# A change to a kernel

A Trainium2 kernel in Tile for eight cores. Each change is traced through the code before it is run; then its result is given, and at the end why.

## The inputs

From the reference program:

~~~python
D_MODEL = 1024
BATCH = 1
SEQ = 256
DEPTH = 1
N_MEM = 256
EPS = 1e-6
NEG = -1e30
ROPE_THETA = 10000.0
MOBA_HEADS = 8
MOBA_HD = 64
MOBA_WIDTH = MOBA_HEADS * MOBA_HD
MOBA_BLOCK = 256
MOBA_TOPK = 3
Q_CHUNK = 128
GMLP_GROUPS = 8
GMLP_GD = 64
GMLP_WIDTH = GMLP_GROUPS * GMLP_GD
GMLP_CHUNK = 128
N_BRANCH = 2
IN_COLS = 3 * MOBA_WIDTH + 2 * GMLP_WIDTH + N_BRANCH * D_MODEL
XA_HEADS = 4
XA_HD = 128
XA_WIDTH = XA_HEADS * XA_HD
PEER_HEADS = 8
PEER_NKEYS = 128
PEER_N = PEER_NKEYS * PEER_NKEYS
PEER_DQ = 256
PEER_TOPK = 16
PEER_TOK_CHUNK = 128
kernel_name = "moba_gmlp_gated_peer_hybrid"
_drawn_inputs = setup_float32
def setup_float32(seed: int = 0) -> dict:
    key = jax.random.key(0)
    ks = jax.random.split(key, 24)
    def nrm(k, shape, scale):
        return jax.random.normal(k, shape, jnp.float32) * scale
    def gain(k, shape):
        return 1.0 + 0.01 * jax.random.normal(k, shape, jnp.float32)
    return {
        "x": nrm(ks[0], (BATCH, SEQ, D_MODEL), 1.0),
        "mem": nrm(ks[1], (BATCH, N_MEM, D_MODEL), 1.0),
        "norm_mix_g": gain(ks[2], (DEPTH, D_MODEL)),
        "w_in": nrm(ks[3], (DEPTH, D_MODEL, IN_COLS), D_MODEL ** -0.5),
        "moba_w_proj": nrm(ks[4], (DEPTH, MOBA_WIDTH, D_MODEL), MOBA_WIDTH ** -0.5),
        "gmlp_norm_g": gain(ks[5], (DEPTH, GMLP_WIDTH)),
        "gmlp_w_s": nrm(ks[6], (DEPTH, GMLP_GROUPS, GMLP_CHUNK, GMLP_CHUNK), GMLP_CHUNK ** -0.5),
        "gmlp_b_s": 1.0 + 0.1 * jax.random.normal(ks[7], (DEPTH, GMLP_GROUPS, GMLP_CHUNK), jnp.float32),
        "gmlp_w_proj": nrm(ks[8], (DEPTH, GMLP_WIDTH, D_MODEL), GMLP_WIDTH ** -0.5),
        "w_out": nrm(ks[9], (DEPTH, D_MODEL, D_MODEL), D_MODEL ** -0.5),
        "norm_xa_g": gain(ks[10], (DEPTH, D_MODEL)),
        "norm_mem_g": gain(ks[11], (DEPTH, D_MODEL)),
        "xa_w_q": nrm(ks[12], (DEPTH, D_MODEL, XA_WIDTH), D_MODEL ** -0.5),
        "xa_w_kv": nrm(ks[13], (DEPTH, D_MODEL, 2 * XA_WIDTH), D_MODEL ** -0.5),
        "xa_w_o": nrm(ks[14], (DEPTH, XA_WIDTH, D_MODEL), XA_WIDTH ** -0.5),
        "norm_ffn_g": gain(ks[15], (DEPTH, D_MODEL)),
        "peer_w_q": nrm(ks[16], (DEPTH, D_MODEL, PEER_HEADS * PEER_DQ), D_MODEL ** -0.5),
        "peer_subkeys": nrm(ks[17], (DEPTH, PEER_HEADS, 2, PEER_NKEYS, PEER_DQ // 2), (PEER_DQ // 2) ** -0.5),
        "peer_w_down": nrm(ks[18], (DEPTH, PEER_N, D_MODEL), D_MODEL ** -0.5),
        "peer_w_up": nrm(ks[19], (DEPTH, PEER_N, D_MODEL), 0.3),
        "final_g": gain(ks[20], (D_MODEL,)),
    }
def setup_float32(seed=0):
    import zlib
    import numpy as np
    out = dict(_drawn_inputs(seed))
    spreads = {}
    factors = {'norm_mix_g': 4.807,
     'gmlp_norm_g': 7.836,
     'norm_xa_g': 8.0,
     'norm_mem_g': 8.0,
     'norm_ffn_g': 32.4,
     'final_g': 34.772}
    for name, (base, spread) in spreads.items():
        noise = np.random.default_rng([zlib.crc32(name.encode()), seed]).standard_normal(out[name].shape)
        drawn = base * np.exp(spread * noise) if base else spread * noise
        out[name] = __import__('jax').numpy.asarray(drawn.astype(out[name].dtype))
    for name, factor in factors.items():
        out[name] = (out[name] * factor).astype(out[name].dtype)
    return out
def setup_inputs():
    return {k: jnp.asarray(v).astype(jnp.bfloat16) for k, v in setup_float32(0).items()}
~~~

## The kernel

This version passes the check below. Parts that the changes do not touch are left out, as marked.

~~~python
import numpy as np
import concourse.bass as bass
from concourse import mybir
BF = mybir.dt.bfloat16
F16 = mybir.dt.float16
F32 = mybir.dt.float32
I32 = mybir.dt.int32
ALU = mybir.AluOpType
ACT = mybir.ActivationFunctionType
AX = mybir.AxisListType
# ... lines 11 to 18 stand in the diff
        "gmlp_w_s": (None, C8, None, None),
        "gmlp_b_s": (None, C8, None),
        "xa_w_kv": (None, None, C8),
        "peer_w_q": (None, None, C8),
        "peer_subkeys": (None, C8, None, None, None),
        "peer_w_down": (None, C8, None),
        "peer_w_up": (None, C8, None),
    }
def kernel(tc, ins, outs):
    nc = tc.nc
    V, S, G, T, Y = nc.vector, nc.scalar, nc.gpsimd, nc.tensor, nc.sync
    pool_cm = tc.sbuf_pool(name="sb", bufs=1)
    ps_cm = tc.psum_pool(name="ps", bufs=8)
    pool = pool_cm.__enter__()
    psp = ps_cm.__enter__()
    wd_cm = tc.sbuf_pool(name="wd", bufs=WDB)
    wdp = wd_cm.__enter__()
    pa_cm = tc.sbuf_pool(name="early", bufs=1)
    early = pa_cm.__enter__()
    late = [None]
    def sb(shape, dt, name, tag=None):
        p = late[0] or early
        return p.tile(shape, dt, name=name, tag=tag or name)
    def keep(shape, dt, name):
        return pool.tile(shape, dt, name=name, tag=name)
    def ps(shape, dt, name):
        return psp.tile(shape, dt, name=name, tag="b")
# ... lines 46 to 56 stand in the diff
    import ml_dtypes
    bfn = ml_dtypes.bfloat16
    eye = np.eye(128, dtype=np.float32)
    tri = np.tril(np.ones((128, 128), np.float32))
    neg = np.where(tri > 0, 0.0, -1e30).astype(np.float32)
    maskn = np.zeros((128, 2, 256), np.float32)
# ... lines 63 to 68 left out
    c_eye = const(eye.astype(bfn), "c_eye")
# ... lines 70 to 72 left out
    code = np.concatenate([(np.arange(8)[:, None] * 16 + np.arange(8)[None, :]).ravel(),
                           np.arange(8, 16), np.arange(8, 16) * 16])
# ... lines 75 to 77 left out
    eyeb = keep([128, 128], BF, "eyeb")
    eyeh = keep([128, 128], F16, "eyeh")
    cf = keep([128, 256], F32, "cf")
    cst = cf[:, 0:128].rearrange("p (j a c) -> p j a c", j=2, a=2)
    eyef = cf[:, 128:256]
    onesf = keep([128, 128], F32, "onesf")
    mhalf = keep([128, 32], F32, "mhalf")
    cb = sb([128, 640], BF, "cb")
# ... lines 86 to 92 stand in the diff
        if gate is not None:
            after(i, gate)
        queue.append(i)
        return i
    x_sb = sb([128, 2, 1024], BF, "x_sb")
# ... lines 98 to 110 stand in the diff
            in_=ins["w_in"][0][:, bass.ds(pid_y * 64 + 512 * g, 64)].rearrange("(k p) c -> p k c", p=128),
        )
    for g in (3, 4, 0, 1, 2):
# ... lines 114 to 133 stand in the diff
    xaq = sb([128, 8, 512], BF, "xaq")
    xao = sb([128, 4, 1024], BF, "xao")
    pq = keep([128, 8, 256], BF, "pq")
    sk = keep([128, 2, 128], BF, "sk")
    wpv = [ins[n][0].rearrange("(r f) n -> f r n", f=64) for n in ("moba_w_proj", "gmlp_w_proj")]
    for i in range(2):
        for b in range(2):
            for r in range(2):
# ... lines 142 to 147 stand in the diff
    xaqv = ins["xa_w_q"][0].rearrange("(k p) n -> p k n", p=128)
    for i in range(4):
        ld(xaq[:, 2 * i:2 * i + 2], xaqv[:, 2 * i:2 * i + 2])
    xaov = ins["xa_w_o"][0].rearrange("(k p) n -> p k n", p=128)
# ... lines 152 to 158 stand in the diff
        t = wdp.tile([128, 1024], BF, name=f"wd{j}", tag="wd")
# ... lines 160 to 168 stand in the diff
    tps = []
    def fold_T(n):
        for _ in range(n):
            j = wd_done[0]
            if j == 16:
                return
            wd_done[0] = j + 1
            tp = ps([128, 8, 128], BF, f"wdtp{j}")
            for k in range(8):
                T.transpose(tp[:, k, :], wd_t[j][:, 128 * k:128 * k + 128], eyeb[:])
            tps.append((j, tp))
            if j + WDB < 16:
                load_wd(j + WDB)
    def fold_C(n, copy):
        for _ in range(n):
            if tps:
# ... lines 185 to 197 stand in the diff
            T.matmul(p[:], dmy[:, 0:128], dmy[:], start=True, stop=True)
# ... lines 199 to 261 stand in the diff
        t = sb([128, 128], F32, f"gug{j}")
        S.activation(t[:], pg[j][:], ACT.Gelu_apprx_tanh, scale=rx[:, j:j + 1])
# ... lines 264 to 296 stand in the diff
        V.tensor_tensor(ta[:], q4, csr[j][:, 0:1, :].to_broadcast([128, 4, 32]), ALU.mult)
        V.tensor_tensor(tb[:], q4, csr[j][:, 1:2, :].to_broadcast([128, 4, 32]), ALU.mult)
        qk = sb([128, 2, 2, 32], F32, f"qk{j}")
        ta4 = ta[:].rearrange("p (q h) c -> p q h c", h=2)
# ... lines 301 to 336 stand in the diff
        V.tensor_scalar(nms[:], nm[:], 0.125, None, ALU.mult)
        p16 = sb([128, 256], F16, f"p16{j}")
# ... lines 339 to 346 stand in the diff
        for i in range(j + 1):
            T.transpose(ptp[:, i, :], p16[:, 128 * i:128 * i + 128], eyeh[:])
        pT = sb([128, 2, 128], F16, f"pT{j}")
        V.tensor_copy(pT[:, :j + 1], ptp[:, :j + 1])
        pTs.append(pT)
    def attend_a(j):
# ... lines 353 to 484 stand in the diff
                    lo = 64 * b
# ... lines 486 to 528 stand in the diff
    xg2 = sb([128, 8, 32], F32, "xg2")
    h2 = sb([128, 8, 2, 32], BF, "h2")
    sq2 = sb([128, 8, 32], F32, "sq2")
    for hf in range(2):
        s_ = slice(4 * hf, 4 * hf + 4)
        V.tensor_tensor(x1T[:, s_], x1p[1][:, s_], x1t[:, s_], ALU.add)
        V.tensor_tensor(xg2[:, s_], x1T[:, s_],
                        gT[:, 4 * hf:4 + 4 * hf].unsqueeze(2).to_broadcast([128, 4, 32]), ALU.mult)
        S.copy(h2[:, s_, 0, :], xg2[:, s_])
        S.activation(sq2[:, s_], x1T[:, s_], ACT.Square)
    for hf in range(2):
        s_ = slice(4 * hf, 4 * hf + 4)
        V.tensor_tensor(h2[:, s_, 1, :], xg2[:, s_], h2[:, s_, 0, :], ALU.subtract)
    def rms_cols(sq, name):
        p = ps([32, 1], F32, name + "_p")
        for k in range(8):
            T.matmul(p[:], sq[:, k, :], onesf[:, 0:1], start=k == 0, stop=k == 7)
        return p
    def rsqrt_cols(p, name):
        r = rsqrt_small(p[:], 1, 1024, name, parts=32)
        dg = sb([32, 32], F32, name + "_dg")
        V.tensor_scalar(dg[:], eyef[0:32, 0:32], r[:], None, ALU.mult)
        o = ps([128, 32], F32, name + "_o")
        T.matmul(o[:], onesf[0:32, :], dg[:], start=True, stop=True)
        return o
    st2 = rms_cols(sq2, "st2")
    q2p = ps([128, 4, 32], F32, "q2p")
    for h in range(4):
        if h == 3:
            r2 = rsqrt_cols(st2, "st2")
            r2s = sb([128, 32], F32, "r2s")
            V.tensor_copy(r2s[:], r2[:])
        for k in range(8):
# ... lines 562 to 584 stand in the diff
    nms2 = sb([128, 1], F32, "nms2")
    V.tensor_scalar(nms2[:], nm2[:], SC2, None, ALU.mult)
# ... lines 587 to 593 stand in the diff
    V.tensor_scalar(p2[:], e2[:], rs2[:], None, ALU.mult)
# ... lines 595 to 601 stand in the diff
    for h in range(4):
        for mt in range(2):
# ... lines 604 to 610 stand in the diff
    for hf in range(2):
        s_ = slice(4 * hf, 4 * hf + 4)
        x2p = ps([128, 4, 32], F32, f"x2p{hf}")
        for nb in range(4 * hf, 4 * hf + 4):
            for h in range(4):
                T.matmul(x2p[:, nb - 4 * hf], xao[:, h, 128 * nb:128 * nb + 128], o2T[:, h],
                         start=h == 0, stop=h == 3)
        V.tensor_tensor(x2T[:, s_], x2p[:], x1T[:, s_], ALU.add)
        S.activation(sq3[:, s_], x2T[:, s_], ACT.Square)
# ... lines 620 to 636 stand in the diff
    skp = ps([128, 2, 128], BF, "skp")
    for a in range(2):
# ... lines 639 to 656 stand in the diff
        ld(gfb[:], ins["final_g"][:].partition_broadcast(16))
    gfb = sb([16, 1024], BF, "gfb")
    sps = []
    for tt in range(2):
        q3T = sb([128, 2, 128], F16, f"q3T{tt}")
        for a in range(2):
            qp = ps([128, 128], F32, f"q3p{tt}{a}")
            for k in range(8):
                T.matmul(qp[:], pq[:, k, 128 * a:128 * a + 128], h3k[:, k, :, 16 * tt:16 * tt + 16],
                         start=k == 0, stop=k == 7)
            (S.copy if tt else V.tensor_copy)(q3T[:, a], qp[:])
        sp = ps([128, 2, 128], F32, f"sp{tt}")
        for a in range(2):
            T.matmul(sp[:, a, :], q3T[:, a, :], skT[:, a, :], start=True, stop=True)
        sps.append(sp)
    act = sb([128, 16, 256], BF, "act")
    aps = {}
    def experts(*js):
        for j in js:
            while wd_done[0] <= j:
                fold_T(1)
                fold_C(1, S.copy)
            if j % 2 == 0:
                aps[j // 2] = ps([128, 2, 256], F32, f"ap{j // 2}")
            for k in range(8):
                T.matmul(aps[j // 2][:, j % 2, :], wdT[:, j, k, :], h3k[:, k], start=k == 0, stop=k == 7)
    def gelu(j2):
        S.activation(act[:, 2 * j2:2 * j2 + 2, :], aps[j2][:], ACT.Gelu_apprx_tanh)
# ... lines 685 to 687 left out
    def route():
# ... lines 689 to 692 left out
        for t in two:
            V.scalar_tensor_tensor(se[t][:].bitcast(I32), sps[t][:].bitcast(I32), -128,
                                   cu[:, 0:256].rearrange("p (a n) -> p a n", a=2), ALU.bitwise_and, ALU.bitwise_or)
# ... lines 696 to 703 left out
        for t in two:
            V.tensor_tensor(cd[:, t, 0:64].rearrange("p (a b) -> p a b", a=8),
                            tv[:, t, 0, 0:8].unsqueeze(2).to_broadcast([128, 8, 8]),
                            tv[:, t, 1:2, 0:8].to_broadcast([128, 8, 8]), ALU.add)
        V.tensor_tensor(cd[:, :, 64:72], tv[:, :, 0, 0:1].to_broadcast([128, 2, 8]), tv[:, :, 1, 8:16], ALU.add)
        V.tensor_tensor(cd[:, :, 72:80], tv[:, :, 1, 0:1].to_broadcast([128, 2, 8]), tv[:, :, 0, 8:16], ALU.add)
        ce = sb([128, 2, 80], F32, "ce")
        V.scalar_tensor_tensor(ce[:].bitcast(I32), cd[:].bitcast(I32), -256,
                               cu[:, 256:336].unsqueeze(1).to_broadcast([128, 2, 80]),
                               ALU.bitwise_and, ALU.bitwise_or)
        ti = sb([128, 2, 2, 16], I32, "ti")
        V.tensor_scalar(ti[:], tv[:].bitcast(I32), 127, None, ALU.bitwise_and)
# ... lines 716 to 726 left out
        V.tensor_scalar(ncv[:], cv[:, :, 0], -1.0, None, ALU.mult)
# ... lines 728 to 730 left out
        for t in two:
            S.activation(ew[:, t], cv[:, t], ACT.Exp, bias=ncv[:, t:t + 1], accum_out=es[:, t:t + 1])
        ab = sb([128, 2, 2, 16], I32, "ab")
        V.tensor_scalar(ab[:, :, 0, :], cv[:].bitcast(I32), 4, 15, ALU.logical_shift_right, ALU.bitwise_and)
        V.tensor_scalar(ab[:, :, 1, :], cv[:].bitcast(I32), 15, None, ALU.bitwise_and)
# ... lines 736 to 741 left out
        for t in two:
            s_ = slice(32 * t, 32 * t + 32)
            V.tensor_tensor(eq[:, s_], iota_a[:].unsqueeze(1).to_broadcast([128, 32, 16]),
                            abf[:, s_].unsqueeze(2).to_broadcast([128, 32, 16]), ALU.is_equal)
        V.reciprocal(rw[:], es[:])
        for t in two:
            s_ = slice(32 * t, 32 * t + 32)
            V.tensor_tensor(em[:, 2 * t:2 * t + 2], eq[:, s_].rearrange("p (a k) n -> p a k n", a=2),
                            tif[:, t].unsqueeze(2).to_broadcast([128, 2, 16, 16]), ALU.mult)
        V.tensor_tensor(pay[:, :, 2], ew[:], rw[:].unsqueeze(2).to_broadcast([128, 2, 16]), ALU.mult)
        with nc.allow_low_precision("one term of each sum is not zero"):
# ... lines 753 to 755 left out
    def post(pay):
        pp = ps([96, 128], BF, "pp")
        T.transpose(pp[:], pay[:].rearrange("p u c k -> p (u c k)"), eyeb[:])
        pT = sb([96, 128], BF, "payT")
        V.tensor_copy(pT[:], pp[:])
        with tc.collective(replica_groups=GROUPS, shared_outs=[rT[:]], sems=1) as cc:
            inc = cc.remote_dma_broadcast_einops(
                rT[:].rearrange("p u c t -> p (u c) t"), pT[:], remote_sem=cc.sems[0],
                rearrange="R (c k) (S t) -> S (R k) c t", sizes=dict(k=16, t=16))
            cc.wait_inc(cc.sems[0], inc, acquire=[rT[:]])
# ... lines 766 to 774 left out
    def table(tt, copies):
# ... lines 776 to 783 left out
        with tc.collective(replica_groups=GROUPS, shared_outs=[gr[tt][:]], sems=1) as cc:
            inc = cc.remote_dma_broadcast_einops(
                gr[tt][:], gs[:].rearrange("p s j t -> p s (j t)"), remote_sem=cc.sems[0],
                rearrange="R p S f -> S p R f")
            cc.wait_inc(cc.sems[0], inc, acquire=[gr[tt][:]])
# ... lines 789 to 817 left out
    for tt in range(2):
        ga = sb([128, 16, 8, 16], BF, f"ga{tt}")
        g4 = gr[tt][:].rearrange("p r (j t) -> p j r t", t=16)
        for jq in range(4):
            s_ = slice(4 * jq, 4 * jq + 4)
# ... lines 823 to 825 left out
    for dh in range(2):
# ... lines 827 to 829 left out
        s_ = slice(512 * dh, 512 * dh + 512)
# ... lines 831 to 840 left out
    def swap(tt, dh):
        o_ = yrs[tt][dh]
        with tc.collective(replica_groups=GROUPS, shared_outs=[o_[:]], sems=1) as cc:
            inc = cc.remote_dma_broadcast_einops(
                o_[:], yss[tt][:, 512 * dh:512 * dh + 512], remote_sem=cc.sems[0],
                rearrange="R (S t) f -> S (R t) f", sizes=dict(t=16))
            cc.wait_inc(cc.sems[0], inc, acquire=[o_[:]])
# ... lines 848 to 850 left out
        for dh in range(2):
# ... lines 852 to 867 left out
    def final(tt):
# ... lines 869 to 876 left out
        with tc.collective(replica_groups=GROUPS, shared_outs=[og[tt][:]], sems=1) as cc:
            inc = cc.remote_dma_broadcast_einops(og[tt][:], of[:], remote_sem=cc.sems[0], repeat="R p f -> S p R f")
            cc.wait_inc(cc.sems[0], inc, acquire=[og[tt][:]])
        Y.dma_start(out=ov[tt], in_=og[tt][:])
# ... lines 881 to 901 left out
~~~

## The check

Each version is built for the chip and then run in the instruction-level simulator with its race detector on. The run must end, and the outputs must be finite and agree with the reference within bounds. A version can fail by a data race, a semaphore race, a deadlock, NaN or inf, wrong values, a read of memory that it has not written, or a refusal by the build. The simulator fills memory that was never written with NaN and refuses most reads of bytes that still belong to an earlier tile. Tile gives a tile its slot at its first write; tiles of one tag take their slots in the order in which the code first writes them, while other ready work may be reordered; a deadlock over slots is found when the kernel is built.

## Change 1, to the kernel above

~~~diff
--- before.py
+++ after.py
@@ -11,8 +11,7 @@
 C8 = ("core_a", "core_b", "hbm")
 GROUPS = [list(range(8))]
 EPS = 1e-6
-DEBUG = False
-WDB = 4
+WDB = 11
 def input_shard_spec():
     return {
         "gmlp_norm_g": (None, C8),
@@ -46,11 +45,6 @@
     def after(load, gate):
         tc.add_manual_dep(load.ins, gate.ins.name, mybir.DependencyInfo(
             mybir.DependencyClass.Sync, mybir.DependencyReason.DATA), reason="load order")
-    def dump(name, ap, dt):
-        if not DEBUG:
-            return
-        d = nc.dram_tensor("dbg_" + name, list(ap.shape), dt)
-        Y.dma_start(out=d[tuple(slice(None) for _ in ap.shape)], in_=ap)
     pid_y = Y.partition_id()
     def const(arr, name):
         return nc.inline_tensor(np.ascontiguousarray(arr), name=name)
@@ -86,7 +80,7 @@
     triu = cb[:, 0:128]
     mask = cb[:, 128:640].rearrange("p (j n) -> p j n", j=2)
     queue = []
-    def ld(out, in_, depth=3, gate=None):
+    def ld(out, in_, depth=4, gate=None):
         i = Y.dma_start(out=out, in_=in_)
         if len(queue) >= depth:
             after(i, queue[-depth])
@@ -98,13 +92,12 @@
     xv = ins["x"][0].rearrange("(j p) d -> p j d", p=128)
     for j in range(2):
         Y.dma_start(out=x_sb[:, j], in_=xv[:, j])
-    pid_y = Y.partition_id()
-    S.dma_start(out=eyeb[:], in_=c_eye[:, :])
+    Y.dma_start(out=eyeb[:], in_=c_eye[:, :])
     graw0 = sb([8, 128], BF, "graw0")
-    S.dma_start(out=graw0[:], in_=ins["norm_mix_g"][0].rearrange("(k p) -> k p", p=128))
+    Y.dma_start(out=graw0[:], in_=ins["norm_mix_g"][0].rearrange("(k p) -> k p", p=128))
     graw = sb([32, 128], BF, "graw")
     wA = sb([128, 8, 320], BF, "wA")
-    mem_sb = sb([128, 2, 1024], BF, "mem_sb", tag="x_sb")
+    mem_sb = sb([128, 2, 1024], BF, "mem_sb")
     def load_wA(g):
         Y.dma_start(
             out=wA[:, :, 64 * g:64 * g + 64],
@@ -114,20 +107,19 @@
         load_wA(g)
     Y.dma_start(out=cf[:], in_=c_f[:, :])
     wg = sb([128, 8, 256], BF, "wg")
-    for b in range(2):
-        ld(wg[:, :, 128 * b:128 * b + 128],
-           ins["w_in"][0][:, bass.ds(pid_y * 128 + 2560 + 1024 * b, 128)].rearrange("(k p) c -> p k c", p=128))
-    for i, n in enumerate(("norm_xa_g", "norm_mem_g", "norm_ffn_g")):
+    Y.dma_start(out=wg[:], in_=ins["w_in"][0][:, bass.ds(pid_y * 256 + 2560, 256)].rearrange("(k p) c -> p k c", p=128))
+    for i, n in ((0, "norm_xa_g"), (2, "norm_ffn_g")):
         Y.dma_start(out=graw[8 * i:8 * i + 8, :], in_=ins[n][0].rearrange("(k p) -> k p", p=128))
     Y.dma_start(out=graw[24:25, :], in_=ins["gmlp_b_s"][0])
-    Y.dma_start(out=mem_sb[:], in_=ins["mem"][0].rearrange("(j p) d -> p j d", p=128))
     Y.dma_start(out=cb[:], in_=c_b[:, :])
     ws = sb([128, 128], BF, "ws")
     Y.dma_start(out=ws[:], in_=ins["gmlp_w_s"][0, 0])
     gnb = sb([128, 64], BF, "gnb")
     Y.dma_start(out=gnb[:], in_=ins["gmlp_norm_g"][0].partition_broadcast(128))
+    ld(mem_sb[:], ins["mem"][0].rearrange("(j p) d -> p j d", p=128))
+    gm = sb([128, 8], BF, "gm")
+    Y.dma_start(out=gm[:], in_=ins["norm_mem_g"][0].rearrange("(p k) -> p k", k=8))
     kvw = sb([128, 8, 128], BF, "kvw")
-    ld(kvw[:], ins["xa_w_kv"][0].rearrange("(k p) c -> p k c", p=128))
     xo = sb([32, 1024], BF, "xo")
     wp = sb([128, 8, 1024], BF, "wp")
     wo = sb([128, 8, 1024], BF, "wo")
@@ -142,6 +134,7 @@
                 o_ = (slice(4 * r, 4 * r + 4), slice(512 * i, 512 * i + 512))
                 ld(wp[(slice(64 * b, 64 * b + 64),) + o_], wpv[b][(slice(None),) + o_])
     ld(xo[:], ins["x"][0][bass.ds(pid_y * 32, 32), :])
+    ld(kvw[:], ins["xa_w_kv"][0].rearrange("(p k) c -> p k c", k=8))
     wov = ins["w_out"][0].rearrange("(k p) n -> p k n", p=128)
     for i in range(8):
         ld(wo[:, i], wov[:, i])
@@ -152,7 +145,6 @@
     for i in range(4):
         ld(xao[:, i], xaov[:, i])
     wdT = keep([128, 16, 8, 128], BF, "wdT")
-    wup = [keep([128, 8, 1024], BF, "wup0")]
     wuv = ins["peer_w_up"][0].rearrange("(j p) d -> p j d", p=128)
     wd_t = []
     def load_wd(j, **kw):
@@ -160,9 +152,10 @@
         ld(t[:], ins["peer_w_down"][0][128 * j:128 * j + 128, :], **kw)
         wd_t.append(t)
     for j in range(WDB):
-        load_wd(j)
-    ld(sk[:], ins["peer_subkeys"][0, 0].rearrange("a n d -> n a d"))
-    ld(pq[:], ins["peer_w_q"][0].rearrange("(k p) n -> p k n", p=128))
+        if j == 4:
+            ld(sk[:], ins["peer_subkeys"][0, 0].rearrange("a n d -> n a d"))
+            ld(pq[:], ins["peer_w_q"][0].rearrange("(k p) n -> p k n", p=128))
+        load_wd(j, depth=4 if j < 4 else 3)
     cu = keep([128, 336], I32, "cu")
     ld(cu[:], c_u[:, :])
     wd_done = [0]
@@ -185,13 +178,13 @@
                 j, tp = tps.pop(0)
                 copy(wdT[:, j], tp[:])
     V.memset(onesf[:], 1.0)
+    tdm = sb([128, 1], F32, "tdm")
+    S.activation(tdm[:], onesf[:, 0:1], ACT.Gelu_apprx_tanh)
+    dmy = sb([128, 512], BF, "dmy")
+    V.memset(dmy[:], 0.0)
     V.memset(mhalf[:], -0.5)
     epsc = keep([128, 1], F32, "epsc")
     V.memset(epsc[:], EPS)
-    dmy = sb([128, 512], BF, "dmy")
-    V.memset(dmy[:], 0.0)
-    tdm = sb([128, 1], F32, "tdm")
-    S.activation(tdm[:], onesf[:, 0:1], ACT.Gelu_apprx_tanh)
     def warm(n):
         p = ps([128, 512], F32, "warm")
         for _ in range(n):
@@ -199,63 +192,96 @@
     ms_cm = tc.manual_schedule(engines={mybir.EngineType.PE, mybir.EngineType.Activation, mybir.EngineType.DVE})
     ms_cm.__enter__()
     warm(6)
+    ssr = sb([128, 8, 2], F32, "ssr")
+    sgr = sb([128, 8, 64], F32, "sgr")
+    ozr = sb([128, 8, 32], F16, "ozr")
+    kvr = sb([128, 8, 512], F16, "kvr")
+    h3r = keep([128, 8, 256], F16, "h3r")
+    cc_cm = tc.collective(replica_groups=GROUPS, shared_outs=[t[:] for t in (ssr, sgr, ozr, kvr, h3r)], sems=5)
+    cc = cc_cm.__enter__()
+    def send(n, out, in_, **kw):
+        inc = cc.remote_dma_broadcast_einops(out, in_, remote_sem=cc.sems[n], **kw)
+        cc.wait_inc(cc.sems[n], inc, acquire=[out])
     gT0 = keep([128, 8], F32, "gT0")
     gT = keep([128, 32], F32, "gT")
     def gain_cols(raw, n, dst, name):
         p = ps([128, 32], BF, name)
         T.transpose(p[:, 0:n], raw[0:n, :], eyeb[0:n, 0:n])
         V.tensor_copy(dst[:, 0:n], p[:, 0:n])
-    gain_cols(graw0, 8, gT0, "gp0")
     def rsqrt_small(ss, n, dim, name, parts=128):
         v = sb([parts, n], F32, name + "_v")
         V.tensor_scalar(v[:], ss, 1.0 / dim, EPS, ALU.mult, ALU.add)
         r = sb([parts, n], F32, name + "_r")
         G.tensor_tensor(r[:], v[:], mhalf[0:parts, 0:n], ALU.pow)
         return r
-    def square_rows(src, j, ss, name):
-        junk = sb([128, 1024], BF, name + "_junk", tag="junk")
-        S.activation(junk[:], src[:, j, :], ACT.Square, accum_out=ss[:, j:j + 1])
-    def gained(src, p2, hl, g_of, name):
-        pt = ps([128, 2, 256], BF, f"{name}_pt{p2}")
+    def squares(src, j, ss, name, vec=False):
+        junk = sb([128, 1024], BF, f"{name}_junk{j}", tag=f"junk{j}")
+        if vec:
+            V.tensor_tensor_reduce(junk[:], src[:, j, :], src[:, j, :], 1.0, 0.0, ALU.mult, ALU.add,
+                                   accum_out=ss[:, j:j + 1])
+        else:
+            S.activation(junk[:], src[:, j, :], ACT.Square, accum_out=ss[:, j:j + 1])
+    def turned(src, p2, dgs, dst, g_of, name, vec=False, lo=None, step=1):
+        pt = ps([128, 2, 256], F32, f"{name}_pt{p2}")
         for i in range(2):
             for j in range(2):
                 k = 2 * p2 + i
-                T.transpose(pt[:, i, 128 * j:128 * j + 128], src[:, j, 128 * k:128 * k + 128], eyeb[:])
+                cols = slice(k, 1024, 8) if step > 1 else slice(128 * k, 128 * k + 128)
+                for n, dg in enumerate(dgs[j]):
+                    T.matmul(pt[:, i, 128 * j:128 * j + 128], src[:, j, cols], dg[:],
+                             start=n == 0, stop=n == len(dgs[j]) - 1)
         for i in range(2):
             k = 2 * p2 + i
-            S.activation(hl[0][:, k, :], pt[:, i, :], ACT.Copy, scale=g_of(k))
-        for i in range(2):
-            k = 2 * p2 + i
-            V.scalar_tensor_tensor(hl[1][:, k, :], pt[:, i, :], g_of(k), hl[0][:, k, :], ALU.mult, ALU.subtract)
-    def diags(r, name):
-        out = []
-        for j in range(2):
-            dg = sb([128, 128], F32, f"{name}_d{j}", tag=f"dg{j}")
-            V.tensor_scalar(dg[:], eyef, r[:, j:j + 1], None, ALU.mult)
-            out.append(dg)
-        return out
-    def bcast_rows(dgs, name):
-        p = ps([128, 256], F32, name + "_p")
-        for j in range(2):
-            T.matmul(p[:, 128 * j:128 * j + 128], onesf[:], dgs[j][:], start=True, stop=True)
-        o = sb([128, 256], F32, name, tag="rows")
-        S.copy(o[:], p[:])
-        return o
-    xg = [sb([128, 8, 256], BF, "x_h"), sb([128, 8, 256], BF, "x_l")]
+            if vec:
+                V.tensor_scalar(dst[:, k, :], pt[:, i, :], g_of(k), None, ALU.mult)
+            else:
+                S.activation(dst[:, k, :], pt[:, i, :], ACT.Copy, scale=g_of(k))
+        if lo is not None:
+            for i in range(2):
+                k = 2 * p2 + i
+                V.scalar_tensor_tensor(lo[:, k, :], pt[:, i, :], g_of(k), dst[:, k, :], ALU.mult, ALU.subtract)
+    xg, xl = (sb([128, 8, 256], F16, n) for n in ("xg", "xl"))
+    hls = (xg, xl)
     ssx = sb([128, 2], F32, "ssx")
-    square_rows(x_sb, 0, ssx, "x")
-    for p2 in range(4):
-        gained(x_sb, p2, xg, lambda k: gT0[:, k:k + 1], "x")
-        if p2 == 1:
-            square_rows(x_sb, 1, ssx, "x")
-            rx = rsqrt_small(ssx[:], 2, 1024, "x")
+    squares(x_sb, 0, ssx, "x", vec=True)
+    squares(x_sb, 1, ssx, "x")
+    rp = sb([128, 2], F32, "rp")
+    V.tensor_scalar(rp[:].bitcast(I32), ssx[:].bitcast(I32), 0x7F000000, 1, ALU.bitwise_xor, ALU.logical_shift_right)
+    V.tensor_scalar(rp[:].bitcast(I32), rp[:].bitcast(I32), 0x3F800000, None, ALU.bitwise_and)
+    dgp = []
+    for j in range(2):
+        dg = sb([128, 128], BF, f"dgp{j}")
+        V.tensor_scalar(dg[:], eyeb[:], rp[:, j:j + 1], 2.0 ** 68, ALU.mult, ALU.mult)
+        dgp.append((dg,))
+    gain_cols(graw0, 8, gT0, "gp0")
+    pg = [ps([128, 128], F32, f"pg{j}") for j in range(2)]
+    pa = [ps([128, 192], F32, f"pa{j}") for j in range(2)]
+    def products(p, lo, hi, p2):
+        for k in (2 * p2, 2 * p2 + 1):
+            for hl in range(2):
+                for j in range(2):
+                    T.matmul(p[j][:], hls[hl][:, k, 128 * j:128 * j + 128], wA[:, k, lo:hi],
+                             start=k == 0 and hl == 0, stop=k == 7 and hl == 1)
+    def pair(p2):
+        turned(x_sb, p2, dgp, xg, lambda k: gT0[:, k:k + 1], "x", lo=xl)
+    pair(0)
+    pair(1)
+    xv_ = sb([128, 2], F32, "xv_")
+    V.tensor_scalar(xv_[:], ssx[:], 1.0 / 1024, EPS, ALU.mult, ALU.add)
+    for i in range(2):
+        V.scalar_tensor_tensor(xv_[:], xv_[:], 2.0 ** 68, rp[:], ALU.mult, ALU.mult)
+    rx = sb([128, 2], F32, "rx")
+    G.tensor_tensor(rx[:], xv_[:], mhalf[:, 0:2], ALU.pow)
+    products(pg, 192, 320, 0)
+    pair(2)
+    products(pg, 192, 320, 1)
+    pair(3)
+    products(pg, 192, 320, 2)
+    products(pa, 0, 192, 0)
+    products(pg, 192, 320, 3)
+    for p2 in range(1, 4):
+        products(pa, 0, 192, p2)
     V.tensor_copy(eyeh[:], eyeb[:])
-    pg = [ps([128, 128], F32, f"pg{j}") for j in range(2)]
-    for k in range(8):
-        for j in range(2):
-            for hl in range(2):
-                T.matmul(pg[j][:], xg[hl][:, k, 128 * j:128 * j + 128], wA[:, k, 192:320],
-                         start=k == 0 and hl == 0, stop=k == 7 and hl == 1)
     ssg = sb([128, 2], F32, "ssg")
     gug = []
     for j in range(2):
@@ -264,33 +290,29 @@
         gug.append(t)
         jk = sb([128, 64], F32, f"ggj{j}")
         S.activation(jk[:], t[:, 64:128], ACT.Square, accum_out=ssg[:, j:j + 1])
-    ssr = sb([128, 8, 2], F32, "ssr")
-    with tc.collective(replica_groups=GROUPS, shared_outs=[ssr[:]], sems=1) as cc:
-        inc = cc.remote_dma_broadcast_einops(ssr[:], ssg[:], remote_sem=cc.sems[0], repeat="R p f -> S p R f")
-        cc.wait_inc(cc.sems[0], inc, acquire=[ssr[:]])
+    send(0, ssr[:], ssg[:], repeat="R p f -> S p R f")
     S.activation(tdm[:], onesf[:, 0:1], ACT.Exp)
-    dgx = diags(rx, "Rx")
+    dgx = []
+    for j in range(2):
+        dg = sb([128, 128], F32, f"dgx{j}")
+        V.tensor_scalar(dg[:], eyef, rx[:, j:j + 1], None, ALU.mult)
+        dgx.append(dg)
+    def bcast_rows(dgs, name):
+        p = ps([128, 256], F32, name + "_p")
+        for j in range(2):
+            T.matmul(p[:, 128 * j:128 * j + 128], onesf[:], dgs[j][:], start=True, stop=True)
+        o = sb([128, 256], F32, name)
+        S.copy(o[:], p[:])
+        return o
     csr = []
     for j in range(2):
         c = sb([128, 2, 32], F32, f"csr{j}")
         V.tensor_scalar(c[:], cst[:, j], rx[:, j:j + 1], None, ALU.mult)
         csr.append(c)
-    pa = []
-    for j in range(2):
-        p = ps([128, 192], F32, f"pa{j}")
-        n = 0
-        for k in range(8):
-            for hl in range(2):
-                T.matmul(p[:], xg[hl][:, k, 128 * j:128 * j + 128], wA[:, k, 0:192], start=n == 0, stop=n == 15)
-                n += 1
-        pa.append(p)
-    qT = sb([128, 256], BF, "qT")
-    kTh = sb([128, 256], BF, "kTh")
-    kTl = sb([128, 256], BF, "kTl")
-    vh, vl = [], []
-    pks = []
+    qkT = sb([64, 2, 256], F32, "qkT")
+    vh = []
     qks = []
-    def rope1(j):
+    def rope(j):
         q4 = pa[j][:, 0:128].rearrange("p (q c) -> p q c", c=32)
         ta = sb([128, 4, 32], F32, f"ropa{j}")
         tb = sb([128, 4, 32], F32, f"ropb{j}")
@@ -301,36 +323,20 @@
         tb4 = tb[:].rearrange("p (q h) c -> p q h c", h=2)
         V.tensor_tensor(qk[:, :, 0, :], ta4[:, :, 0, :], tb4[:, :, 1, :], ALU.subtract)
         V.tensor_tensor(qk[:, :, 1, :], ta4[:, :, 1, :], tb4[:, :, 0, :], ALU.add)
-        qkf = qk[:].rearrange("p q h c -> p q (h c)")
-        pk = sb([128, 3, 2, 64], BF, f"pk{j}")
-        kb = qkf[:, 1:2, :].to_broadcast([128, 2, 64])
-        S.copy(pk[:, 0, 0, :], qkf[:, 0, :])
-        S.copy(pk[:, 1, :, :], kb)
-        qks.append((qkf, kb, pk))
-        h = sb([128, 64], BF, f"vh{j}")
+        qks.append(qk)
+        h = sb([128, 64], F16, f"vh{j}")
         S.activation(h[:], pa[j][:, 128:192], ACT.Copy, scale=rx[:, j:j + 1])
         vh.append(h)
-        pks.append(pk)
-    def rope2(j):
-        qkf, kb, pk = qks[j]
-        V.tensor_tensor(pk[:, 0, 1, :], qkf[:, 0, :], pk[:, 0, 0, :], ALU.subtract)
-        V.tensor_tensor(pk[:, 2, :, :], kb, pk[:, 1, :, :], ALU.subtract)
-    def rope3(j):
-        l = sb([128, 64], BF, f"vl{j}")
-        V.scalar_tensor_tensor(l[:], pa[j][:, 128:192], rx[:, j:j + 1], vh[j][:], ALU.mult, ALU.subtract)
-        vl.append(l)
     def flip(j):
-        tp = ps([128, 3, 128], BF, f"qktp{j}")
-        for i in range(3):
-            T.transpose(tp[:, i, :], pks[j][:, i].rearrange("p a c -> p (a c)"), eyeb[:])
-        for i, d in enumerate((qT, kTh, kTl)):
-            V.tensor_copy(d[:, 128 * j:128 * j + 128], tp[:, i, :])
+        tp = ps([64, 2, 128], F32, f"qktp{j}")
+        for i in range(2):
+            T.transpose(tp[:, i, :], qks[j][:, i].rearrange("p h c -> p (h c)"), eyef)
+        V.tensor_copy(qkT[:, :, 128 * j:128 * j + 128], tp[:])
     def scores(j):
         n = 128 * (j + 1)
         sc = ps([128, 256], F32, f"sc{j}")
         T.matmul(sc[:, :n], eyeb[:], mask[:, j, :n], start=True, stop=False)
-        T.matmul(sc[:, :n], qT[:, 128 * j:128 * j + 128], kTh[:, :n], start=False, stop=False)
-        T.matmul(sc[:, :n], qT[:, 128 * j:128 * j + 128], kTl[:, :n], start=False, stop=True)
+        T.matmul(sc[:, :n], qkT[:, 0, 128 * j:128 * j + 128], qkT[:, 1, :n], start=False, stop=True)
         nm = sb([128, 1], F32, f"nm{j}")
         V.tensor_reduce(nm[:], sc[:, :n], AX.X, ALU.max, negate=True)
         nms = sb([128, 1], F32, f"nms{j}")
@@ -339,8 +345,8 @@
         sm = sb([128, 1], F32, f"sm{j}")
         S.activation(p16[:, :n], sc[:, :n], ACT.Exp, bias=nms[:], scale=0.125, accum_out=sm[:])
         return p16, sm
-    ozp = [sb([128, 2, 128], BF, f"ozp{j}") for j in range(2)]
-    oz = sb([128, 8, 2, 32], BF, "oz")
+    ozp = [sb([128, 128], F16, f"ozp{j}") for j in range(2)]
+    oz = sb([128, 8, 32], F16, "oz")
     pTs, ops_ = [], []
     def attend_t(j, p16):
         ptp = ps([128, 2, 128], F16, f"ptp{j}")
@@ -353,132 +359,97 @@
         pT = pTs[j]
         op = ps([128, 64], F32, f"op{j}")
         for i in range(j + 1):
-            T.matmul(op[:], pT[:, i, :], vh[i][:], start=i == 0, stop=False)
-            T.matmul(op[:], pT[:, i, :], vl[i][:], start=False, stop=i == j)
+            T.matmul(op[:], pT[:, i, :], vh[i][:], start=i == 0, stop=i == j)
         ops_.append(op)
-    def ship(j):
-        tp = ps([128, 2, 128], BF, f"oztp{j}")
-        for h in range(2):
-            T.transpose(tp[:, h, :], ozp[j][:, h, :], eyeb[:])
-        o_, i_ = oz[:, 4 * j:4 * j + 4].rearrange("p s h t -> p h s t"), tp[:].rearrange("p h (s t) -> p h s t", t=32)
-        if j == 0:
-            S.copy(o_, i_)
-        else:
-            V.tensor_copy(o_, i_)
     gp2 = {}
     def gates(b, ks):
         if b not in gp2:
             gp2[b] = ps([128, 256], F32, f"gate{b}")
         for k in ks:
-            for hl in range(2):
-                T.matmul(gp2[b][:], wg[:, k, 128 * b:128 * b + 128], xg[hl][:, k, :],
-                         start=k == 0 and hl == 0, stop=k == 7 and hl == 1)
-    mg = [sb([128, 8, 256], BF, "m_h"), sb([128, 8, 256], BF, "m_l")]
-    ssm = sb([128, 2], F32, "ssm")
-    def mem_pair(p2):
-        gained(mem_sb, p2, mg, lambda k: gT[:, 8 + k:9 + k], "m")
-    rope1(0)
-    rope2(0)
-    rope1(1)
-    Rx = bcast_rows(dgx, "Rx")
-    gates(0, range(4))
-    flip(0)
-    rope2(1)
-    gates(0, range(4, 6))
-    flip(1)
-    gain_cols(graw, 25, gT, "gp")
-    square_rows(mem_sb, 0, ssm, "m")
-    ssum = sb([128, 2], F32, "ssum")
-    V.tensor_reduce(ssum[:], ssr[:].rearrange("p r j -> p j r"), AX.X, ALU.add)
-    rv = rsqrt_small(ssum[:], 2, 512, "rv")
-    s0 = scores(0)
-    s1 = scores(1)
-    rope3(0)
-    rope3(1)
-    wtp = ps([128, 128], BF, "wtp")
-    T.transpose(wtp[:], ws[:], eyeb[:])
-    wmT = sb([128, 128], BF, "wmT")
-    V.tensor_tensor(wmT[:], wtp[:], triu, ALU.mult)
-    gates(0, range(6, 8))
-    attend_t(0, s0[0])
-    vns = []
-    vnh = [sb([128, 64], BF, f"vnh{j}") for j in range(2)]
-    vnl = [sb([128, 64], BF, f"vnl{j}") for j in range(2)]
-    for j in range(2):
-        vn = sb([128, 64], F32, f"vn{j}")
-        V.scalar_tensor_tensor(vn[:], gug[j][:, 64:128], rv[:, j:j + 1], gnb[:], ALU.mult, ALU.mult)
-        S.copy(vnh[j][:], vn[:])
-        vns.append(vn)
-    attend_t(1, s1[0])
-    square_rows(mem_sb, 1, ssm, "m")
-    for j in range(2):
-        V.tensor_tensor(vnl[j][:], vns[j][:], vnh[j][:], ALU.subtract)
-    attend_a(0)
-    zps = []
-    for j in range(2):
-        zp = ps([128, 64], F32, f"zp{j}")
-        T.matmul(zp[:], wmT[:], vnh[j][:], start=True, stop=False)
-        T.matmul(zp[:], wmT[:], vnl[j][:], start=False, stop=True)
-        zps.append(zp)
-        if j == 0:
-            attend_a(1)
-    gates(1, range(3))
-    zus = []
-    for j in range(2):
-        zu = sb([128, 64], F32, f"zu{j}")
-        V.scalar_tensor_tensor(zu[:], zps[j][:], gT[:, 24:25], gug[j][:, 0:64], ALU.add, ALU.mult)
-        S.copy(ozp[j][:, 0, 64:128], zu[:])
-        zus.append(zu)
-    rss = []
-    for j, s_ in ((0, s0), (1, s1)):
-        rs = sb([128, 1], F32, f"rs{j}")
-        V.reciprocal(rs[:], s_[1][:])
-        S.activation(ozp[j][:, 0, 0:64], ops_[j][:], ACT.Copy, scale=rs[:])
-        rss.append(rs)
-    for j in range(2):
-        V.tensor_tensor(ozp[j][:, 1, 64:128], zus[j][:], ozp[j][:, 0, 64:128], ALU.subtract)
-        V.scalar_tensor_tensor(ozp[j][:, 1, 0:64], ops_[j][:], rss[j][:], ozp[j][:, 0, 0:64], ALU.mult, ALU.subtract)
-    for j in range(2):
-        ship(j)
-    rm = rsqrt_small(ssm[:], 2, 1024, "m")
-    ozr = sb([128, 8, 64], BF, "ozr")
-    with tc.collective(replica_groups=GROUPS, shared_outs=[ozr[:]], sems=1) as cc:
-        inc = cc.remote_dma_broadcast_einops(
-            ozr[:], oz[:].rearrange("p s h t -> p s (h t)"), remote_sem=cc.sems[0], rearrange="R p S f -> S p R f")
-        cc.wait_inc(cc.sems[0], inc, acquire=[ozr[:]])
+            T.matmul(gp2[b][:], wg[:, k, 128 * b:128 * b + 128], xg[:, k, :], start=k == 0, stop=k == 7)
     sg = sb([128, 8, 2, 32], F32, "sg")
     def gate_out(b):
         gt = sb([128, 256], F32, f"gt{b}")
         V.tensor_tensor(gt[:], gp2[b][:], Rx[:], ALU.mult)
         S.activation(gt[:], gt[:], ACT.Tanh, scale=0.5)
         G.tensor_scalar(sg[:, :, b, :], gt[:].rearrange("p (s t) -> p s t", t=32), 0.5, 0.5, ALU.mult, ALU.add)
+    rope(0)
+    rope(1)
+    Rx = bcast_rows(dgx, "Rx")
+    gates(0, range(4))
+    flip(0)
+    gates(0, range(4, 8))
+    flip(1)
+    gates(1, range(4))
+    gain_cols(graw, 25, gT, "gp")
+    gTm = sb([128, 8], F32, "gTm")
+    V.tensor_copy(gTm[:], gm[:])
+    ssum = sb([128, 2], F32, "ssum")
+    V.tensor_reduce(ssum[:], ssr[:].rearrange("p r j -> p j r"), AX.X, ALU.add)
+    rv = rsqrt_small(ssum[:], 2, 512, "rv")
+    s0 = scores(0)
+    s1 = scores(1)
     gate_out(0)
-    mem_pair(0)
-    mem_pair(1)
-    gates(1, range(3, 8))
+    wtp = ps([128, 128], BF, "wtp")
+    T.transpose(wtp[:], ws[:], eyeb[:])
+    wmT = sb([128, 128], F32, "wmT")
+    V.tensor_tensor(wmT[:], wtp[:], triu, ALU.mult)
+    gates(1, range(4, 8))
+    attend_t(0, s0[0])
+    vn = []
+    for j in range(2):
+        t = sb([128, 64], F32, f"vn{j}")
+        V.scalar_tensor_tensor(t[:], gug[j][:, 64:128], rv[:, j:j + 1], gnb[:], ALU.mult, ALU.mult)
+        vn.append(t)
+    attend_t(1, s1[0])
+    attend_a(0)
+    ssm = sb([128, 2], F32, "ssm")
+    squares(mem_sb, 0, ssm, "m")
+    zps = []
+    for j in range(2):
+        zp = ps([128, 64], F32, f"zp{j}")
+        T.matmul(zp[:], wmT[:], vn[j][:], start=True, stop=True)
+        zps.append(zp)
+        if j == 0:
+            attend_a(1)
     gate_out(1)
-    mem_pair(2)
-    mem_pair(3)
-    sgr = sb([128, 8, 64], F32, "sgr")
-    with tc.collective(replica_groups=GROUPS, shared_outs=[sgr[:]], sems=1) as cc:
-        inc = cc.remote_dma_broadcast_einops(
-            sgr[:], sg[:].rearrange("p s b t -> p s (b t)"), remote_sem=cc.sems[0], rearrange="R p S f -> S p R f")
-        cc.wait_inc(cc.sems[0], inc, acquire=[sgr[:]])
+    send(1, sgr[:], sg[:].rearrange("p s b t -> p s (b t)"), rearrange="R p S f -> S p R f")
+    for j in range(2):
+        V.scalar_tensor_tensor(ozp[j][:, 64:128], zps[j][:], gT[:, 24:25], gug[j][:, 0:64], ALU.add, ALU.mult)
+    for j, s_ in ((0, s0), (1, s1)):
+        rs = sb([128, 1], F32, f"rs{j}")
+        V.reciprocal(rs[:], s_[1][:])
+        S.activation(ozp[j][:, 0:64], ops_[j][:], ACT.Copy, scale=rs[:])
+    otp = ps([128, 2, 128], F16, "otp")
+    for j in range(2):
+        T.transpose(otp[:, j, :], ozp[j][:], eyeh[:])
+    V.tensor_copy(oz[:].rearrange("p s t -> p (s t)"), otp[:].rearrange("p j t -> p (j t)"))
+    send(2, ozr[:], oz[:], rearrange="R p S f -> S p R f")
+    mg = sb([128, 8, 256], F16, "mg")
+    squares(mem_sb, 1, ssm, "m", vec=True)
+    rm = rsqrt_small(ssm[:], 2, 1024, "m")
+    dgm = []
+    for j in range(2):
+        dh, dl = sb([128, 128], BF, f"dgmh{j}"), sb([128, 128], BF, f"dgml{j}")
+        V.tensor_scalar(dh[:], eyeb[:], rm[:, j:j + 1], None, ALU.mult)
+        V.scalar_tensor_tensor(dl[:], eyeb[:], rm[:, j:j + 1], dh[:], ALU.mult, ALU.subtract)
+        dgm.append((dh, dl))
+    for p2 in range(2):
+        turned(mem_sb, p2, dgm, mg, lambda k: gTm[:, k:k + 1], "m", vec=p2 % 2 == 1, step=8)
     kvp = ps([128, 256], F32, "kvp")
     def kv_part(ks):
         for k in ks:
-            for hl in range(2):
-                T.matmul(kvp[:], kvw[:, k, :], mg[hl][:, k, :], start=k == 0 and hl == 0, stop=k == 7 and hl == 1)
+            T.matmul(kvp[:], kvw[:, k, :], mg[:, k, :], start=k == 0, stop=k == 7)
     xop = ps([128, 8, 32], BF, "xop")
     for k in range(8):
         T.transpose(xop[:, k, :], xo[:, 128 * k:128 * k + 128], eyeb[0:32, 0:32])
     xoT = sb([128, 8, 32], F32, "xoT")
     S.copy(xoT[:], xop[:])
-    sg4 = sgr[:].rearrange("p c (b t) -> p c b t", b=2)
-    mhl = sb([128, 8, 2, 32], BF, "mhl")
+    sg4 = sgr[:].rearrange("p (b q) (i t) -> p b (q i) t", b=2, i=2)
+    mh = sb([128, 8, 32], F16, "mh")
     ys2 = []
     for hf in range(2):
-        y = [ps([128, 4, 64], F32, f"y{b}{hf}") for b in range(2)]
+        y = [ps([128, 4, 32], F32, f"y{b}{hf}") for b in range(2)]
         for c in range(4 * hf, 4 * hf + 4):
             for r in range(8):
                 for b in range(2):
@@ -486,43 +457,31 @@
                     T.matmul(y[b][:, c - 4 * hf, :], wp[lo:lo + 64, r, 128 * c:128 * c + 128],
                              ozr[lo:lo + 64, r, :], start=r == 0, stop=r == 7)
         ys2.append(y)
-    kv_part(range(8))
-    dgm = diags(rm, "Rm")
-    Rm = bcast_rows(dgm, "Rm")
     x1p = [ps([128, 8, 32], F32, f"x1p{hf}") for hf in range(2)]
     x1t = sb([128, 8, 32], F32, "x1t")
+    kvs = sb([128, 2, 256], F16, "kvs")
     for hf in range(2):
         mt_ = []
         cs_ = slice(4 * hf, 4 * hf + 4)
         for b in range(2):
-            t = sb([128, 4, 2, 32], F32, f"mt{b}{hf}", tag=f"mt{b}")
-            V.tensor_tensor(t[:], ys2[hf][b][:].rearrange("p c (h t) -> p c h t", h=2),
-                            sg4[:, cs_, b:b + 1, :].to_broadcast([128, 4, 2, 32]), ALU.mult)
+            t = sb([128, 4, 32], F32, f"mt{b}{hf}", tag=f"mt{b}")
+            V.tensor_tensor(t[:], ys2[hf][b][:], sg4[:, b, cs_, :], ALU.mult)
             mt_.append(t)
-        V.tensor_tensor(mt_[0][:], mt_[0][:], mt_[1][:], ALU.add)
-        mf = sb([128, 4, 32], F32, f"mf{hf}", tag="mf")
-        V.tensor_tensor(mf[:], mt_[0][:, :, 0, :], mt_[0][:, :, 1, :], ALU.add)
-        S.copy(mhl[:, cs_, 0, :], mf[:])
-        V.tensor_tensor(mhl[:, cs_, 1, :], mf[:], mhl[:, cs_, 0, :], ALU.subtract)
+        V.tensor_tensor(mh[:, cs_], mt_[0][:], mt_[1][:], ALU.add)
         if hf == 0:
-            kvf = sb([128, 256], F32, "kvf")
-            V.tensor_tensor(kvf[:], kvp[:], Rm[:], ALU.mult)
-            kvs = sb([128, 2, 256], BF, "kvs")
-            S.copy(kvs[:, 0, :], kvf[:])
-            V.tensor_tensor(kvs[:, 1, :], kvf[:], kvs[:, 0, :], ALU.subtract)
-            kvr = sb([128, 8, 512], BF, "kvr")
-            with tc.collective(replica_groups=GROUPS, shared_outs=[kvr[:]], sems=1) as cc:
-                inc = cc.remote_dma_broadcast_einops(
-                    kvr[:], kvs[:].rearrange("p h m -> p (h m)"), remote_sem=cc.sems[0], repeat="R p f -> S p R f")
-                cc.wait_inc(cc.sems[0], inc, acquire=[kvr[:]])
-            kv4 = kvr[:].rearrange("p r (h m) -> p r h m", h=2)
+            for p2 in range(2, 4):
+                turned(mem_sb, p2, dgm, mg, lambda k: gTm[:, k:k + 1], "m", vec=p2 % 2 == 1, step=8)
+            kv_part(range(8))
         for nb in range(8):
             for c in range(4 * hf, 4 * hf + 4):
-                for hl in range(2):
-                    T.matmul(x1p[hf][:, nb], wo[:, c, 128 * nb:128 * nb + 128], mhl[:, c, hl, :],
-                             start=c == 4 * hf and hl == 0, stop=c == 4 * hf + 3 and hl == 1)
+                T.matmul(x1p[hf][:, nb], wo[:, c, 128 * nb:128 * nb + 128], mh[:, c, :],
+                         start=c == 4 * hf, stop=c == 4 * hf + 3)
+        if hf == 0:
+            S.copy(kvs[:, 0], kvp[:])
+            V.tensor_tensor(kvs[:, 1], kvp[:], kvs[:, 0], ALU.subtract)
+            send(3, kvr[:], kvs[:].rearrange("p h m -> p (h m)"), repeat="R p f -> S p R f")
+    kv4 = kvr[:].rearrange("p r (h m) -> p r h m", h=2)
     V.tensor_tensor(x1t[:], x1p[0][:], xoT[:], ALU.add)
-    v16 = sb([128, 4, 256], F16, "v16")
     vtp = ps([128, 2, 4, 128], F16, "vtp")
     vm = sb([128, 2, 4, 128], F16, "vm")
     x1T = keep([128, 8, 32], F32, "x1T")
@@ -562,23 +521,20 @@
             for hl in range(2):
                 T.matmul(q2p[:, h], xaq[:, k, 128 * h:128 * h + 128], h2[:, k, hl, :],
                          start=k == 0 and hl == 0, stop=k == 7 and hl == 1)
-    V.tensor_tensor(v16[:], kv4[:, 4:8, 0, :], kv4[:, 4:8, 1, :], ALU.add)
     for h in range(4):
         for mt in range(2):
-            T.transpose(vtp[:, mt, h, :], v16[:, h, 128 * mt:128 * mt + 128], eyeh[:])
+            T.transpose(vtp[:, mt, h, :], kv4[:, 4 + h, 0, 128 * mt:128 * mt + 128], eyeh[:])
     q2t = sb([128, 4, 32], F32, "q2t")
     V.tensor_tensor(q2t[:], q2p[:], r2s[:].unsqueeze(1).to_broadcast([128, 4, 32]), ALU.mult)
-    q2 = sb([128, 2, 4, 32], BF, "q2")
+    q2 = sb([128, 2, 4, 32], F16, "q2")
     S.copy(q2[:, 0], q2t[:])
     S.copy(vm[:], vtp[:])
     V.tensor_tensor(q2[:, 1], q2t[:], q2[:, 0], ALU.subtract)
-    fold_T(1)
     sc2 = ps([128, 256], F32, "sc2")
     for i, (l, m) in enumerate(((0, 0), (0, 1), (1, 0))):
         for h in range(4):
             T.matmul(sc2[32 * h:32 * h + 32, :], q2[:, l, h, :], kv4[:, h, m, :],
                      start=i == 0, stop=i == 2, tile_position=(0, 32 * h))
-    fold_T(2)
     nm2 = sb([128, 1], F32, "nm2")
     V.tensor_reduce(nm2[:], sc2[:], AX.X, ALU.max, negate=True)
     SC2 = 128.0 ** -0.5
@@ -587,7 +543,6 @@
     e2 = sb([128, 256], F32, "e2")
     sm2 = sb([128, 1], F32, "sm2")
     S.activation(e2[:], sc2[:], ACT.Exp, bias=nms2[:], scale=SC2, accum_out=sm2[:])
-    fold_C(2, S.copy)
     rs2 = sb([128, 1], F32, "rs2")
     V.reciprocal(rs2[:], sm2[:])
     p2 = sb([128, 256], F16, "p2")
@@ -595,7 +550,6 @@
     p2p = ps([128, 2, 128], F16, "p2p")
     for mt in range(2):
         T.transpose(p2p[:, mt, :], p2[:, 128 * mt:128 * mt + 128], eyeh[:])
-    fold_T(1)
     p2T = sb([128, 2, 128], F16, "p2T")
     V.tensor_copy(p2T[:], p2p[:])
     o2p = ps([128, 4, 32], F32, "o2p")
@@ -604,7 +558,6 @@
             T.matmul(o2p[:, h], vm[:, mt, h, :], p2T[:, mt, 32 * h:32 * h + 32], start=mt == 0, stop=mt == 1)
     o2T = sb([128, 4, 32], F16, "o2T")
     V.tensor_copy(o2T[:], o2p[:])
-    fold_C(1, S.copy)
     x2T = keep([128, 8, 32], F32, "x2T")
     xg3 = sb([128, 8, 32], F32, "xg3", tag="xg2")
     sq3 = sb([128, 8, 32], F32, "sq3", tag="sq2")
@@ -620,17 +573,12 @@
         V.tensor_tensor(xg3[:, s_], x2T[:, s_],
                         gT[:, 16 + 4 * hf:20 + 4 * hf].unsqueeze(2).to_broadcast([128, 4, 32]), ALU.mult)
     st3 = rms_cols(sq3, "st3")
-    fold_T(1)
     r3 = rsqrt_cols(st3, "st3")
-    fold_C(1, S.copy)
     h3 = keep([128, 8, 32], F16, "h3")
     V.tensor_tensor(h3[:], xg3[:], r3[:].unsqueeze(1).to_broadcast([128, 8, 32]), ALU.mult)
-    h3r = keep([128, 8, 256], F16, "h3r")
-    with tc.collective(replica_groups=GROUPS, shared_outs=[h3r[:]], sems=1) as cc:
-        inc = cc.remote_dma_broadcast_einops(
-            h3r[:], h3[:].rearrange("p k t -> p (k t)"), remote_sem=cc.sems[0], repeat="R p f -> S p R f")
-        cc.wait_inc(cc.sems[0], inc, acquire=[h3r[:]])
-        h3_sent = cc.last_trigger
+    send(4, h3r[:], h3[:].rearrange("p k t -> p (k t)"), repeat="R p f -> S p R f")
+    h3_sent = cc.last_trigger
+    cc_cm.__exit__(None, None, None)
     sel = keep([128, 16], BF, "sel")
     with nc.allow_low_precision("sum of one-hot rows"):
         V.tensor_reduce(sel[:], eyeb[:].rearrange("p (r t) -> p t r", t=16), AX.X, ALU.add)
@@ -639,18 +587,16 @@
         T.transpose(skp[:, a, :], sk[:, a, :], eyeb[:])
     skT = keep([128, 2, 128], BF, "skT")
     V.tensor_copy(skT[:], skp[:])
-    fold_T(4)
-    fold_C(1, S.copy)
-    fold_C(1, V.tensor_copy)
-    fold_C(1, S.copy)
-    fold_C(1, V.tensor_copy)
+    for i in range(4):
+        fold_T(1)
+        fold_C(1, V.tensor_copy if i % 2 else S.copy)
     h3k = h3r[:].rearrange("p r (k t) -> p k r t", t=32)
     pa_cm.__exit__(None, None, None)
     pc_cm = tc.sbuf_pool(name="late", bufs=1, reuse_waits="tile")
     late[0] = pc_cm.__enter__()
     iota = sb([128, 128, 16], BF, "iota")
     ld(iota[:], c_iota[:, :, :])
-    wup.append(sb([128, 8, 1024], BF, "wup1"))
+    wup = [sb([128, 8, 1024], BF, f"wup{i}") for i in range(2)]
     def load_late():
         for i in range(16):
             ld(wup[i // 8][:, i % 8], wuv[:, i], depth=1 if i == 0 else 3)
~~~

### Trace

1. Hunks in order:
   - `WDB` goes from 4 to 11, so there are 11 slots of tag "wd"; `dump` goes.
   - `ld` depth becomes 4.
   - The ACT loads of `eyeb` and `graw0` move to SP; `mem_sb` gets its own tag.
   - `wg` becomes one load of 256 columns.
   - The gain loop into `graw` drops `norm_mem_g`, and a new tile `gm` takes it.
   - `kvw` uses "(p k) c" and loads later.
   - `wup` moves to the late pool; `sk` and `pq` load after wd3.
   - One collective with five semaphores replaces the early ones, through `send`.
   - `squares`, `turned`, `rp`, `dgp` and `products` replace `gained`.
   - Attention uses `qkT` F32, and `ozp`, `oz` and `ozr` F16.
   - The gates lose the low half, and `sg4` has a new view.
   - `mg`, `dgm` and `gTm` serve memory; `mh`, `kvs` and `kvr` are F16.
   - The early folds go, and four remain after h3.

2. Gate columns. Core r reads columns 2560+256r onward. Branch 0 is 2560..3583, which is cores 0..3; branch 1 is cores 4..7. Core 0, b=0 holds channels 0..127; core 3, b=1 holds 896..1023; core 4, b=0 is branch 1, channel 0. The view `"p (b q) (i t) -> p b (q i) t"` gives source 4b+q and block 2q+i. The strides of q (64) and i (32) merge, since 64 = 2*32. The layout matches `wo` block c.

3. Power-of-two prescale. For x the sum of squares is near 1024, exponent 137. 137 XOR 254 is 119, shifted is 59, and the mask keeps it: 2^-68. `dgp` multiplies by 2^68, giving 1. Then `xv_` is multiplied by (2^68*rp) twice and raised to -0.5, which divides out that scale. Bits go through the shift unconverted in raw-bit mode, as the Trainium skill's page on DVE scalar operands says. For exponent 138 the XOR is 116, shifted 58, so the scale is 0.5, also compensated.

4. Memory side. `slice(k, 1024, 8)` puts channel 8p+k on partition p. `gm` with "(p k)" holds gain 8p+k, and `kvw[:, k]` holds row 8p+k. All three agree. `rm` is folded into `dgm`, so no `Rm` is needed. `gTm` is written from `gm` before `turned` reads it.

5. PSUM slots, eight of tag "b". First writes run warm, x_pt0 and the others, gp0, pg0, pg1, then further pt tiles and pa0, pa1. The transient pt tiles are released by their copies. In the projection, y00, y10, y01, y11, m_pt2, m_pt3, kvp and x1p0 are eight; x1p1 follows after the y tiles of hf 0 are read by the multiplies. Does any tile wait on a reader placed behind it? The readers of y00 and y10 stand before the products of x1p0, so no such cycle appears.

6. Semaphores. `send(0..4)` uses `cc.sems[0]` to `cc.sems[4]`, each once, and each wait acquires its own buffer. The five buffers are distinct tiles. Within this collective no semaphore serves two sends, so an increment of one cannot meet another's wait.

7. Folding. j=0..10 load up front. `fold_T` for j=0..3 loads 11..14, and j=4 loads 15. Load 11 needs wd0 released by the transposes of fold 0, which need wd0's load, `eyeb`, a bank and the PE work written before them. The loads of `iota` and `wup` follow 14; 15 waits on fold 4. None of folds 0..4 needs a load queued after its own, so no cycle shows.

8. Space. "wd" grows by 7*2048 = 14336 bytes, `mem_sb` by 4096, and `kvr` stays 8192. `wup0` leaves the kept pool, 16384 bytes, for the late one. `x_l`, `m_l`, several BF pairs and `rows` shrink. The full total cannot be formed, as the late tiles are partly left out.

9. Who writes `graw`? It is `sb([32, 128], BF, "graw")`, a tile of its own tag. The writers after the change:
   - `for i, n in ((0, "norm_xa_g"), (2, "norm_ffn_g"))` writes `graw[8 * i:8 * i + 8, :]`: i=0 gives rows 0..7, i=2 gives rows 16..23.
   - `graw[24:25, :]` takes `gmlp_b_s`, row 24.

   Rows 8..15 formerly came from i=1, `norm_mem_g`. That iteration is gone.

10. Who reads it? `gain_cols(graw, 25, gT, "gp")` still runs `T.transpose(p[:, 0:n], raw[0:n, :], eyeb[0:n, 0:n])` with n=25, so it reads partitions 0..24, rows 8..15 among them. Could a memset or a left-out line cover them? The lines between the creation of `graw` and this call all stand printed or in the diff. The memsets there touch `onesf`, `dmy`, `mhalf` and `epsc`. Nothing writes those eight rows, 8*256 bytes.

11. Does it matter that nothing uses gT[:, 8:16]? Later uses are gT[:, 0:8], gT[:, 16:24] and gT[:, 24:25], so the values may be dead. The read itself still takes place, on every core and every schedule. The bytes hold NaN, and `V.tensor_copy(dst[:, 0:n], p[:, 0:n])` reads columns 8 to 15 with the others. If the transpose contracts with the identity (`in.T @ identity`), NaN*0 would also spoil the other 17 columns. Either way the first event is the operand read of unwritten rows.

12. Remaining places. `T.transpose` of F32 `qks` into an F32 bank keeps the dtype. `otp` is F16 from F16 with `eyeh`, written by `V.tensor_copy(eyeh[:], eyeb[:])` beforehand. `tdm` reads `onesf` after its memset. `wmT` and `vn` are both F32. `ozp` has no unwritten half: 0:64 and 64:128 are both written before the transpose. `kv4[:, 4 + h, 0, ...]` is F16 with `eyeh`. These give no earlier fault.

13. Weighing. The gate columns, prescale, memory permutation and semaphores close. One fault is certain on all schedules: the transpose of 25 rows of `graw`, of which rows 8..15 have no writer any more. It is met during attention, before any output. The expected report is a read of memory never written. A NaN report is the nearest alternative, and a pass is possible only if such a read is tolerated and the transpose moves rows without mixing them.

Verdict before the run: it reads memory that it has not written, or goes out of bounds (chance of passing: 14 in 100).

### Result

The version produced NaN or inf.

~~~text
concourse.bass_interp.WorkerFailure: Worker process crashed during simulation: 1 (exit code 1), 2 (exit code 1), 3 (exit code 1), 4 (exit code 1), 5 (exit code 1), 6 (exit code 1), 7 (exit code 1), 8 (exit code 1)
Worker 1 raised bass_rust.NonfiniteError: gp_428 has 1024 nan elements, 32%
(The other workers' errors are in this exception's `raised`, and on stderr.)
~~~

## Trying a fix

Steps 9 to 11 found this fault: `graw` rows 8..15 lost their writer. Through the PE transpose they become columns 8..15 of the PSUM tile "gp": 8*128 = 1024 NaN elements of 25*128 = 3200, which is the reported 32%. The other 17 columns stayed finite.

~~~diff
--- before.py
+++ after.py
@@ -97,4 +97,5 @@
     Y.dma_start(out=graw0[:], in_=ins["norm_mix_g"][0].rearrange("(k p) -> k p", p=128))
     graw = sb([32, 128], BF, "graw")
+    V.memset(graw[:], 0.0)
     wA = sb([128, 8, 320], BF, "wA")
     mem_sb = sb([128, 2, 1024], BF, "mem_sb")
~~~

The memset gives all 32 rows a finite value, and the loads of rows 0..7, 16..23 and 24 follow it because Tile orders overlapping writes. Columns 8..15 of `gT` become unused zeros. No slot, semaphore or byte is added. SP waits once for an early VectorE memset that depends on nothing. What remains is the part of the kernel after "gp", which this run did not reach: F16 accuracy and sends 1 to 4 of the new collective. Chance of passing: 77 in 100.

The patched version passed the check.

The run confirms that rows 8..15 were the fault and that nothing else stops this version in the check; the patched version was not run on a chip. The memset writes all 32 rows before the transpose, so no unwritten row is read. It puts zeros where no printed line uses the result, so as far as the printed lines show it only quiets the check: the columns of `gT` that the kernel uses hold the same values as before. It gives up a little freedom: the three loads into `graw` now wait for VectorE. Restoring the loop entry i=1 would also do, at the price of a second load of `norm_mem_g`.

## Why change 1 failed

The deciding rule comes from the check and the message: unwritten memory is NaN, and a NaN in a result that a later instruction reads, as the copy into `gT` reads "gp", can stop the run even where nothing uses the copied values. Before the change, the entry `"norm_mem_g"` at i=1 wrote those rows.

On a chip the rows would hold stale bytes; if the transpose there moves rows without mixing them, as in this run, they land in columns 8..15 of `gT`, which no printed line reads, and only the checker objects (not run).

The trace in hindsight. Steps 9 and 10 reached the real cause, but the kind of report was misjudged: the run stopped on NaN in the transpose's output, not on a refused read.

False steps:
- 13, "The expected report is a read of memory never written": it is a NonfiniteError.
- 11, "Either way the first event is the operand read": the first event reported is the NaN output.
- 5, "warm, x_pt0 and the others, gp0": `gp0` precedes `x_pt0` and `x_pt1`; the rest of that order holds.
- 8, "`x_l`" and "`rows` shrink": `xl` keeps 4096 bytes and `Rx` 1024.

The count of NaN elements settles step 11's doubt: they did not spread to the other columns. Step 8's total rested on left-out lines; the patched version adds no tile to it and passed.

To carry over. When one entry is dropped from a loop that packs rows of a shared tile, compare the rows still written with the full range that later instructions read, even where the resulting columns have no user; in this simulator an unwritten row that a PE transpose reads can stop the run as NaN in the transpose's output.
